# A change to a kernel

A Trainium2 kernel in Tile. Each change is traced through the code before it is run; then its result is given, and at the end why.

## The inputs

From the reference program:

~~~python
D_MODEL = 1024
BATCH = 1
SEQ = 512
DEPTH = 2
GRID_W = 64
CTX_LEN = 256
N_MIXERS = 2
HEAD_DIM = 64
NORM_EPS = 1e-6
ATTN_SCALE = HEAD_DIM ** -0.5
A_HEADS = 16
A_KV_HEADS = 4
A_GROUP = A_HEADS // A_KV_HEADS
A_WIDTH = A_HEADS * HEAD_DIM
A_KV_WIDTH = A_KV_HEADS * HEAD_DIM
A_IN = 2 * A_WIDTH + 2 * A_KV_WIDTH
ROPE_THETA = 10000.0
ROPE_AXIS_DIM = HEAD_DIM // 2
ROPE_HALF = ROPE_AXIS_DIM // 2
Q_BLOCK = 128
B_HEADS = 16
B_WIDTH = B_HEADS * HEAD_DIM
B_IN = 4 * B_WIDTH
WIN_R = 8
WIN_C = 16
N_A_LAYERS = (DEPTH + N_MIXERS - 1) // N_MIXERS
N_B_LAYERS = DEPTH // N_MIXERS
DEPTH_2 = 1
M_HEADS = 4
M_HEAD_DIM = 256
M_WIDTH = M_HEADS * M_HEAD_DIM
M_CHUNK = 64
CONV_WIDTH = 4
N_HEADS = 8
N_KV_GROUPS = 2
N_HPG = N_HEADS // N_KV_GROUPS
N_HEAD_DIM = 64
N_WIDTH = N_HEADS * N_HEAD_DIM
N_KV_WIDTH = N_KV_GROUPS * N_HEAD_DIM
CMP_BLOCK = 32
CMP_STRIDE = 16
CMP_HIDDEN = 128
SEL_BLOCK = 64
SEL_TOPK = 16
WINDOW = 512
ROPE_THETA_2 = 500000.0
ROPE_DIM = N_HEAD_DIM // 4
def setup_inputs(seed=0):
    out = dict(first_inputs(seed))
    for name, value in second_inputs(seed + 1).items():
        if name != "x":
            out[name + "_2"] = value
    return out
def setup_inputs(seed=0):
    import zlib
    import numpy as np
    out = dict(_drawn_inputs(seed))
    spreads = {}
    factors = {'ctx': 2.834,
     'norm_g': 8.0,
     'b_mod': 8.0,
     'a_q_norm_g': 8.0,
     'a_k_norm_g': 8.0,
     'b_rpb': 8.0,
     'final_norm_g': 2.75,
     'norm_g_2': 3.229,
     'conv_q_b_2': 64.0,
     'conv_k_b_2': 64.0,
     'b_igate_2': 200.0,
     'mh_norm_g_2': 6.322,
     'cmp_pos_k_2': 8.0,
     'cmp_w1_k_2': 3.198,
     'cmp_w2_k_2': 3.309,
     'cmp_pos_v_2': 7.344,
     'b_nsa_gate_2': 8.0}
    for name, (base, spread) in spreads.items():
        noise = np.random.default_rng([zlib.crc32(name.encode()), seed]).standard_normal(out[name].shape)
        drawn = base * np.exp(spread * noise) if base else spread * noise
        out[name] = __import__('jax').numpy.asarray(drawn.astype(out[name].dtype))
    for name, factor in factors.items():
        out[name] = (out[name] * factor).astype(out[name].dtype)
    return out
~~~

## The kernel

This version passes the check below. Parts that the changes do not touch are left out, as marked.

~~~python
import math
from contextlib import ExitStack
import numpy as np
import concourse.bass as bass
import concourse.tile as tile
from concourse import mybir
from concourse._compat import with_exitstack
F32 = mybir.dt.float32
F32R = mybir.dt.float32r
I32 = mybir.dt.int32
AF = mybir.ActivationFunctionType
ALU = mybir.AluOpType
AX = mybir.AxisListType
PSUM = bass.MemoryType.PSUM
T, LC, D = 512, 256, 1024
NT = T + LC
KC = D // 128
EPS = 1e-6
NEG = -1e30
SEGS = ((0, T, 0), (T, NT, 1))
VEC = {}
# ... lines 22 to 41 left out
        lo, hi = CST[name]
# ... lines 43 to 49 left out
    half = np.arange(8, dtype=np.float32)
# ... lines 51 to 59 left out
    for qt in range(4):
# ... lines 61 to 63 left out
    row, col = (tok % 8).astype(np.float32), (tok // 8).astype(np.float32)
# ... lines 65 to 69 left out
    qc, ms = p // 8, []
    for i, k0, n in ((0, 0, 24), (1, 8, 32), (3, 40, 24)):
# ... lines 72 to 78 left out
P_OFF = {}
_n = 0
for _name, _w in (("m_q", 1024), ("m_k", 1024), ("m_v", 1024), ("m_o", 1024), ("m_z", 1024), ("m_i", 4), ("m_f", 4),
                  ("n_q", 512), ("n_kc", 128), ("n_vc", 128), ("n_ks", 128), ("n_vs", 128), ("n_kw", 128),
# ... lines 83 to 94 stand in the diff
    def run(self):
        self.setup()
# ... lines 97 to 110 stand in the diff
    def v(self, name, i=0, n=1):
        lo, _ = VEC[name]
        return self.vec[:, lo + i:lo + i + n]
    def c(self, name):
        lo, hi = CST[name]
        p0 = CPART[name]
        return self.csts[p0][:, lo - p0:hi - p0]
# ... lines 118 to 123 left out
    def setup(self):
# ... lines 125 to 128 left out
        self.x0 = []
# ... lines 130 to 140 left out
        th = self.const.tile([128, KC, 2], F32, name="cth")
        nc.scalar.activation(th, self.cT, AF.Tanh, scale=0.5)
        nc.vector.scalar_tensor_tensor(cs[:, :, 0:2], th, 1.0, self.cT, op0=ALU.add, op1=ALU.mult)
# ... lines 144 to 154 stand in the diff
            for r in range(2):
                for q in range(4):
                    k = 4 * r + q
                    nc.tensor.matmul(p[32 * q:32 * q + 32, :256], self.cs[:, k, :], w[:, k, :], start=r == 0,
                                     stop=r == 1, tile_position=(0, 32 * q))
            ev = self.wp.tile([128, 256], F32, name="modev", tag="modev", bufs=1)
            nc.scalar.copy(ev, p[:, :256])
            pm = self.pt()
            for i in range(2):
                nc.tensor.matmul(pm[:, 2 * i:2 * i + 2], ev[:, i * 128:(i + 1) * 128], self.c("sel"), start=True,
                                 stop=True)
            nc.vector.tensor_tensor(self.mod[l][:, 2 * j:2 * j + 2, :],
                                    pm[:, 0:4].rearrange("p (a b) -> p a b", a=2),
                                    self.vec[:, lo + 2 * j:lo + 2 * j + 2].unsqueeze(2).to_broadcast([128, 2, 2]),
                                    op=ALU.add)
            if j == 7:
                nlo, nhi = VEC[f"ng{l}"]
# ... lines 172 to 177 stand in the diff
        return self.mod[l][:, 16 + k, w:w + 1]
    def rsqrt(self, pool, ms, n, name):
        nc = self.nc
        p = ms.shape[0]
        v = pool.tile([128, n], F32, name=name + "v", tag="rsv", bufs=2)[:p]
        nc.vector.tensor_scalar(v, ms, EPS, None, op0=ALU.add)
        y = pool.tile([128, n], F32, name=name, tag=name, bufs=2)[:p]
        yi = y.bitcast(I32)
        nc.vector.tensor_scalar(yi, v.bitcast(I32), 1, None, op0=ALU.logical_shift_right)
        nc.vector.tensor_scalar(yi, yi, -1, 0x5F3759DF, op0=ALU.mult, op1=ALU.add)
# ... lines 188 to 221 stand in the diff
        for k in range(KC):
# ... lines 223 to 229 stand in the diff
                if lo >= n:
                    continue
                nc.scalar.activation(hh[:, lo:hi], t[:, lo:hi], AF.Identity, bias=self.sh(l, k, w),
                                     scale=self.G[l][:, k, w:w + 1])
                nc.gpsimd.tensor_scalar(t[:, lo:hi], t[:, lo:hi], self.G[l][:, k, w:w + 1], self.sh(l, k, w),
                                        op0=ALU.mult, op1=ALU.add)
            nc.vector.tensor_tensor(hl, t, hh.bitcast(F32), op=ALU.subtract)
            hs.append((hh, hl))
        return hs
    def wload(self, name, col, n, nk=KC):
        nc = self.nc
        w2 = self.a[name].rearrange("(k p) n -> p k n", p=128)
        raw = self.wp.tile([128, KC, 256], F32, name="raw", tag="raw", bufs=self.wbufs[0])[:, :nk, :n]
# ... lines 243 to 251 stand in the diff
    def mm3(self, out, w, hs, lo, hi):
# ... lines 253 to 260 left out
    def mm3t(self, out, w, hs, tok, n0=0, n=None):
        wh, wl = w
        mm = self.nc.tensor.matmul
        nk = len(hs)
        sl = slice(n0, None if n is None else n0 + n)
        for k in range(nk):
            xh, xl = hs[k]
            mm(out, tok(xh), wh[:, k, sl], start=k == 0, stop=False)
            mm(out, tok(xh), wl[:, k, sl], start=False, stop=False)
            mm(out, tok(xl), wh[:, k, sl], start=False, stop=k == nk - 1)
    def silu2(self, pool, dst, ps, n):
        th = pool.tile([128, n], F32, name="th", tag="tmp", bufs=4)
        self.nc.scalar.activation(th, ps, AF.Tanh, scale=0.5)
        self.nc.vector.scalar_tensor_tensor(dst, th, 1.0, ps, op0=ALU.add, op1=ALU.mult)
# ... lines 275 to 287 left out
            self.nc.gpsimd.dma_start(dst[s * 64:(s + 1) * 64], hl[h * 64:(h + 1) * 64, s, :n])
# ... lines 289 to 300 stand in the diff
        nc.vector.reciprocal(rc, sm)
        dg = pool.tile([128, 128], F32, name="dg", tag="dg", bufs=3)
        nc.vector.tensor_scalar(dg, self.ident, rc, gain, op0=ALU.mult, op1=ALU.mult)
        return dg
# ... lines 305 to 322 left out
    def keys_a(self, la, hs, w, KD):
        nc = self.nc
        kg = la.tile([128, NT], F32, name="kg", tag="tmp", bufs=4)
        sq = la.tile([128, NT], F32, name="sq", tag="tmp", bufs=4)
        for lo, hi, _ in SEGS:
            p = self.pj()
            self.mm3(p[:, :hi - lo], w, hs, lo, hi)
            nc.scalar.activation(kg[:, lo:hi], p[:, :hi - lo], AF.Copy, scale=self.v("kg"))
            nc.scalar.activation(sq[:, lo:hi], p[:, :hi - lo], AF.Square)
# ... lines 332 to 345 stand in the diff
        nc.vector.tensor_tensor(hl[:, 1], kg, hl[:, 0].bitcast(F32), op=ALU.subtract)
        for h in range(2):
            kd = la.tile([128, 2, NT], F32R, name="KD", tag="KD", bufs=3)
            self.dup(kd, hl, h)
            KD.append(kd)
    def layer_a(self):
        nc, tc = self.nc, self.tc
# ... lines 353 to 370 stand in the diff
            V = la.tile([128, 6, 256], F32, name="Va")
            self.keys_a(la, hs, self.half(wk, 0), KD)
            w = self.wload("a_w_in", 1280, 256)
            for i in range(6):
# ... lines 375 to 390 stand in the diff
                    p = self.pj()
                    self.mm3(p[:, :hi - lo], w, hs, lo, hi)
                    nc.scalar.activation(qg[:, lo:hi], p[:, :hi - lo], AF.Copy, scale=self.v("qg"))
# ... lines 394 to 397 left out
                rs = la.tile([128, 2, 12], F32, name="rs", tag="rs", bufs=2)
# ... lines 399 to 401 left out
                hl = la.tile([128, 2, NT], F32R, name="hl", tag="hl", bufs=1)
                nc.scalar.copy(hl[:, 0], qg)
                nc.vector.tensor_tensor(hl[:, 1], qg, hl[:, 0].bitcast(F32), op=ALU.subtract)
# ... lines 405 to 433 stand in the diff
                    for b in range(nb):
                        for h in range(2):
                            nc.tensor.matmul(o[h * 64:(h + 1) * 64, :128], V[:, k0 // 128 + b, kv * 64:(kv + 1) * 64],
# ... lines 437 to 443 stand in the diff
            for c in range(8):
                if c % 2 == 0:
                    raw = self.wload("a_w_out", c * 128, 256)
# ... lines 447 to 450 left out
                for lo, hi, s in SEGS:
                    p = self.pj()
                    self.mm3(p[:, :hi - lo], w, os_, lo, hi)
                    nc.vector.scalar_tensor_tensor(x1[s], p[:, :hi - lo], self.gate(0, c, s), xr[:, lo:hi],
                                                   op0=ALU.mult, op1=ALU.add)
                nc.sync.dma_start(self.xsave[c], x1[0])
# ... lines 457 to 465 stand in the diff
        for k, t in enumerate(chunks):
            hh = self.hp.tile([128, n], F32R, name=f"Hh{k}", tag=f"Hh{k}", bufs=1)
            hl = self.hp.tile([128, n], F32R, name=f"Hl{k}", tag=f"Hl{k}", bufs=1)
# ... lines 469 to 474 left out
    def layer_b(self):
        nc, tc = self.nc, self.tc
        VTOK = (None, 64, 192, 320, 512, 640)
        KEYS = ((0, 192), (64, 256), (192, 256), (320, 192))
        BLK = (((0, 64, 0, 0), (64, 128, 0, 1), (192, 128, 0, 4), (320, 128, 0, 5)),
# ... lines 480 to 489 stand in the diff
                for u in range(2):
                    for q in range(2):
                        nc.gpsimd.tensor_copy(e[:, u, q * 64:(q + 1) * 64], hs[k][u][:, q * 448:q * 448 + 64])
                edge.append((e[:, 0], e[:, 1]))
            OZ = []
            BM = [lb.tile([128, 640], F32, name=f"BM{i}") for i in range(2)]
# ... lines 496 to 516 stand in the diff
                    self.mm3(p[:, :hi - lo], w, hs, lo, hi)
                    nc.scalar.copy(hl[:, 0, lo:hi], p[:, :hi - lo])
                    nc.vector.tensor_tensor(hl[:, 1, lo:hi], p[:, :hi - lo], hl[:, 0, lo:hi].bitcast(F32),
                                            op=ALU.subtract)
# ... lines 521 to 527 stand in the diff
                nc.scalar.activation(hl[:, 0], p, AF.Copy, scale=0.125)
                nc.vector.scalar_tensor_tensor(hl[:, 1], p, 0.125, hl[:, 0].bitcast(F32), op0=ALU.mult,
                                               op1=ALU.subtract)
# ... lines 531 to 541 stand in the diff
                                      bass.AP(tensor=self.a["rpb"].tensor,
                                              offset=self.a["rpb"].offset + 2 * j * 8 * 376 + (15 - u) * 8,
                                              ap=[[376, 8], [8 * 376, 2], [1, 256]]))
                for h in range(2):
                    for c0, n, r0 in ((0, 192, 64), (192, 256, 0), (448, 192, 0)):
                        nc.gpsimd.tensor_tensor(BM[h][:, c0:c0 + n], rb[:, h, r0:r0 + n], mnb[:, c0:c0 + n],
                                                op=ALU.add)
                for qt in range(4):
                    k0, nl = KEYS[qt]
# ... lines 551 to 557 stand in the diff
                                nc.tensor.matmul(s[:, lo:hi], q, KD[:, h, u, c0:c0 + hi - lo], start=u == 0,
                                                 stop=u == 1)
                        P = lb.tile([128, 512], F32, name="Pb", tag="Pb", bufs=3)[:, :nk]
                        mx = lb.tile([128, 6], F32, name="mxb", tag="mxb", bufs=4)
# ... lines 562 to 573 left out
                    for b, (_, n, s0, vt) in enumerate(BLK[qt]):
                        for h in range(2):
                            hc = (2 * (j % 2) + h) * 64
                            nc.tensor.matmul(o[h * 64:(h + 1) * 64, :128], V[s0:s0 + n, vt, hc:hc + 64],
# ... lines 578 to 584 stand in the diff
            for c in range(8):
                if c % 2 == 0:
                    raw = self.wload("b_w_out", c * 128, 256)
# ... lines 588 to 593 left out
                nc.vector.scalar_tensor_tensor(x2.rearrange("p (r c) -> p c r", r=8),
                                               p.rearrange("p (c r) -> p c r", r=8), self.gate(1, c, 0),
                                               xr.rearrange("p (c r) -> p c r", r=8), op0=ALU.mult,
                                               op1=ALU.add)
# ... lines 598 to 606 stand in the diff
            nc.vector.tensor_tensor(t, t, ms[:, 4:8], op=ALU.mult)
# ... lines 608 to 615 stand in the diff
            nc.vector.scalar_tensor_tensor(x, x, self.v("fg", k), R[:, :T], op0=ALU.mult, op1=ALU.mult)
            t = hp.tile([128, T], F32, name="ht", tag="tmp", bufs=4)
# ... lines 618 to 621 left out
            nc.vector.scalar_tensor_tensor(hl, t, self.v("ng2", k), hh.bitcast(F32), op0=ALU.mult, op1=ALU.subtract)
            hs.append((hh, hl))
# ... lines 624 to 633 stand in the diff
            self.gates(lm, zp, hs)
            ya = self.mlstm(lm, zp, hs)
        with tc.tile_pool(name="ln", bufs=1) as ln:
            yb = self.nsa(ln, zp, hs)
        with tc.tile_pool(name="lf", bufs=1) as lf:
            self.merge(lf, zp, hs, ya, yb)
    def gates(self, lm, zp, hs):
        nc = self.nc
        w2 = self.a["w_in_2"].rearrange("(k p) n -> p k n", p=128)
        raw = self.wp.tile([128, KC, 256], F32, name="raw", tag="raw", bufs=self.wbufs[0])[:, :, :96]
        hi = self.wp.tile([128, KC, 256], F32R, name="whi", tag="whi", bufs=self.wbufs[1])[:, :, :96]
        lo = self.wp.tile([128, KC, 256], F32R, name="wlo", tag="wlo", bufs=self.wbufs[1])[:, :, :96]
# ... lines 646 to 653 stand in the diff
        nc.sync.dma_start(gb, self.a["gb"])
# ... lines 655 to 663 left out
        pm = self.pt()
# ... lines 665 to 671 left out
        nc.scalar.activation(t, t, AF.Exp, scale=-1.0)
        nc.scalar.activation(t, t, AF.Ln, bias=1.0)
# ... lines 674 to 681 left out
        pm = self.pt()
# ... lines 683 to 696 left out
        nc.scalar.activation(u, p, AF.Identity, bias=self.v(cb, c), scale=self.v(cw, 24 + c))
# ... lines 698 to 702 left out
        nc.scalar.activation(th, u, AF.Tanh, scale=0.5)
        nc.vector.scalar_tensor_tensor(dst, th, 1.0, u, op0=ALU.add, op1=ALU.mult)
    def mlstm(self, lm, zp, hs):
# ... lines 706 to 708 left out
        ya = []
        for hd in range(4):
# ... lines 711 to 726 left out
            for c in range(2):
# ... lines 728 to 732 left out
                p = self.pj()
                self.mm3(p, self.half(wz, c), hs, 0, T)
# ... lines 735 to 741 stand in the diff
            gm = lm.tile([128, T], F32, name="gm", tag="gm", bufs=2)
            nc.scalar.activation(ng, pg[:, :T], AF.Copy, scale=-1.0)
            nc.gpsimd.tensor_tensor(gm.rearrange("p (a b) -> p a b", a=4), ng.rearrange("p (a b) -> p a b", a=4),
                                    self.c("causT").unsqueeze(1).to_broadcast([128, 4, 128]), op=ALU.add)
# ... lines 746 to 752 stand in the diff
                nc.scalar.activation(dd[:, t0:t0 + 128], gm[:, t0:t0 + 128], AF.Exp, bias=self.ccol[:, j, hd:hd + 1])
# ... lines 754 to 780 left out
            nb = lm.tile([128, 4], F32, name="nb", tag="nb", bufs=2)
# ... lines 782 to 787 left out
                    nc.tensor.transpose(pts[c][:, i * 128:(i + 1) * 128], num[:, i, c * 128:(c + 1) * 128], self.ident)
# ... lines 789 to 794 stand in the diff
        nc = self.nc
        pi = pool.tile([128, T], I32, name="posi", tag="tmp", bufs=4)
# ... lines 797 to 833 left out
            w = self.wp.tile([128, 16, 128], F32, name="raw", tag="raw", bufs=self.wbufs[0])
# ... lines 835 to 849 left out
        pm = self.pt()
# ... lines 851 to 854 left out
    def nsa(self, ln, zp, hs):
# ... lines 856 to 864 left out
        kcT = vc = None
        for u, wname in ((0, "cmp_w1_k"), (1, "cmp_w1_v")):
# ... lines 867 to 871 left out
            pm = self.pt()
            if u == 0:
                for h in range(2):
# ... lines 875 to 886 stand in the diff
            p = self.pj()
# ... lines 888 to 898 left out
        w2 = self.a["w_in_2"].rearrange("(k p) n -> p k n", p=128)
        raw = self.wp.tile([128, KC, 256], F32, name="raw", tag="raw", bufs=self.wbufs[0])
        hi = self.wp.tile([128, KC, 256], F32R, name="whi", tag="whi", bufs=self.wbufs[1])
# ... lines 902 to 909 stand in the diff
            self.mm3t(p[:, :256], (hi, lo), hs, lambda x: x[:, i * 128:(i + 1) * 128])
            nc.scalar.copy(V[:, i, :], p[:, :256])
        gc = ln.tile([128, 24], F32, name="gc0")
        nc.vector.tensor_scalar(gc, self.gn[:, 0, :], self.c("rowv"), None, op0=ALU.mult)
        yb = []
        for j in range(4):
# ... lines 916 to 923 left out
            t = ln.tile([128, T], F32, name="qt", tag="tmp", bufs=4)
# ... lines 925 to 929 left out
            Q = ln.tile([128, 2, T], F32R, name="Q", tag="Q", bufs=2)
# ... lines 931 to 936 left out
            for qt in range(4):
                qs = slice(qt * 128, (qt + 1) * 128)
                nk = (qt + 1) * 128
# ... lines 940 to 946 stand in the diff
                    P, dg = self.nsa_probs(ln, s[:, :31], mcmp[:, qt, :], 31, gate)
                    units.append((h, vc[:31, g * 64:(g + 1) * 64], self.turn(ln, P, dg, [(0, 31, 0)])[:31, 0, :]))
# ... lines 949 to 955 stand in the diff
                        P, dg = self.nsa_probs(ln, s[:, :nk], caus[:, 512 - nk:], nk,
                                               self.gn[:, qt, hd * 3 + 1 + br:hd * 3 + 2 + br])
# ... lines 958 to 961 left out
                for h in range(2):
                    us = [u for u in units if u[0] == h]
# ... lines 964 to 969 stand in the diff
        nc = self.nc
        P = ln.tile([128, 512], F32, name="P", tag="P", bufs=3)[:, :n]
        mx = ln.tile([128, 4], F32, name="mx", tag="mx", bufs=4)
# ... lines 973 to 975 left out
        nc.scalar.activation(P, P, AF.Exp, bias=mx[:, 1:2], scale=0.125, accum_out=mx[:, 2:3])
        nc.vector.reciprocal(mx[:, 3:4], mx[:, 2:3])
        dg = ln.tile([128, 128], F32, name="dg", tag="dg", bufs=3)
        nc.vector.tensor_scalar(dg, self.ident, mx[:, 3:4], gate, op0=ALU.mult, op1=ALU.mult)
        return P, dg
    def merge(self, lf, zp, hs, ya, yb):
# ... lines 982 to 1003 left out
        for c in range(8):
# ... lines 1005 to 1014 left out
            nc.gpsimd.tensor_tensor(ta, ta, tb, op=ALU.add)
            hh = lf.tile([128, T], F32R, name="mgh", tag=f"mgh{c}")
# ... lines 1017 to 1022 stand in the diff
# ... lines 1023 to 1036 left out
        s1 = lf.tile([128, 4], F32, name="s1")
        nc.vector.tensor_reduce(s1, ss, axis=AX.X, op=ALU.add)
# ... lines 1039 to 1045 left out
    def mm3t_add(self, out, w, hs, tok):
        wh, wl = w
        mm = self.nc.tensor.matmul
        nk = len(hs)
        for k in range(nk):
            xh, xl = hs[k]
# ... lines 1052 to 1060 stand in the diff
    I = {k: np.asarray(v) for k, v in inp.items()}
# ... lines 1062 to 1109 left out
~~~

## The check

Each version is built for the chip and then run in the instruction-level simulator with its race detector on. The run must end, and the outputs must be finite and agree with the reference within bounds. A version can fail by a data race, a semaphore race, a deadlock, NaN or inf, wrong values, a read of memory that it has not written, or a refusal by the build. The simulator fills memory that was never written with NaN and refuses most reads of bytes that still belong to an earlier tile. Tile gives a tile its slot at its first write; tiles of one tag take their slots in the order in which the code first writes them, while other ready work may be reordered; a deadlock over slots is found when the kernel is built. The race detector takes semaphore waits and drains, with what follows from them, as order. Queue order serves between TensorE's matmuls and transposes, except in the row-tile case below; on another engine it does not order a compute instruction's write after an earlier compute instruction's read, whatever the distance. It also counts as data races, when nothing orders them, two engines on one PSUM bank and 32-partition quadrant, reads included; two matmuls from different row tiles of one tiling mode into one bank and quadrant; and two Pool instructions in which different Q7 cores both read or both write the same 16 partitions, the cores being counted from each operand's start partition. A wait on an engine's compute instruction covers its earlier compute instructions. Most reads of SBUF or PSUM bytes last written under another tensor's name are refused, padding included.

## Change 1, to the kernel above

~~~diff
--- before.py
+++ after.py
@@ -83,12 +83,13 @@
                   ("n_vw", 128), ("n_g", 24), ("n_z", 512), ("g_a", 1024), ("g_b", 1024)):
     P_OFF[_name] = _n
     _n += _w
+MODS = [(0, i) for i in range(8, 12)] + [(1, i) for i in range(12)]
+PB = [(2, 3, 2, 1), (2, 3, 2, 1), (2, 3, 2, 1)]
 class Net:
-    def __init__(self, ctx, tc, a, out):
-        self.ctx, self.tc, self.nc, self.a, self.out = ctx, tc, tc.nc, a, out
+    def __init__(self, ctx, tc, a, out, dbg=None):
+        self.ctx, self.tc, self.nc, self.a, self.out, self.dbg = ctx, tc, tc.nc, a, out, dbg
         self.const = ctx.enter_context(tc.tile_pool(name="const", bufs=1))
         self.xp = ctx.enter_context(tc.tile_pool(name="xp", bufs=1))
-        self.ps = ctx.enter_context(tc.tile_pool(name="ps", bufs=1, space=PSUM))
         self.wide = True
         dram = ctx.enter_context(tc.tile_pool(name="dr", bufs=1, space=bass.MemoryType.DRAM))
         self.xsave = dram.tile([KC, 128, T], F32, name="xsave")
@@ -97,14 +98,19 @@
         self.layer_a()
         self.layer_b()
         self.second()
+    def probe(self, name, ap):
+        if self.dbg and name in self.dbg:
+            if ap.dtype == F32R:
+                ap = ap.bitcast(F32)
+            self.nc.sync.dma_start(self.dbg[name], ap)
     def pj(self):
-        return self.ps.tile([128, 512], F32, name="pj", tag="pj", bufs=2)
+        return self.ps.tile([128, 512], F32, name="pj", tag="pj", bufs=self.pb[0])
     def pt(self):
-        return self.ps.tile([128, 512], F32, name="pt", tag="pt", bufs=1)
-    def s2(self):
-        return self.ps.tile([128, 1024], F32, name="s2", tag="s2", bufs=2)
+        return self.ps.tile([128, 512], F32, name="pt", tag="pt", bufs=self.pb[2])
+    def s1(self):
+        return self.ps.tile([128, 512], F32, name="s1", tag="s1", bufs=self.pb[1])
     def po(self):
-        return self.ps.tile([128, 512], F32, name="po", tag="po", bufs=1)
+        return self.ps.tile([128, 512], F32, name="po", tag="po", bufs=self.pb[3])
     def xpair(self, k):
         return (self.xp.tile([128, T], F32, name=f"C{k}", tag=f"C{k}"),
                 self.xp.tile([128, LC], F32, name=f"D{k}", tag=f"D{k}"))
@@ -144,11 +150,11 @@
         self.cs = cs
         self.mod = [self.const.tile([128, 24, 2], F32, name=f"mod{l}") for l in range(2)]
         self.G = [self.const.tile([128, 8, 2], F32, name=f"G{l}") for l in range(2)]
-    def modulation(self, l):
+    def modulation(self, l, js):
         nc = self.nc
         wm = self.a["w_mod"][l].rearrange("(k p) n -> p k n", p=128)
         lo = VEC[f"bm{l}"][0]
-        for j in range(12):
+        for j in js:
             w = self.wp.tile([128, KC, 256], F32, name="raw", tag="raw", bufs=self.wbufs[0])
             nc.sync.dma_start(w, wm[:, :, j * 256:(j + 1) * 256])
             p = self.pj()
@@ -172,6 +178,7 @@
                 nc.vector.scalar_tensor_tensor(self.G[l], self.mod[l][:, 8:16, :], 1.0,
                                                self.vec[:, nlo:nhi].unsqueeze(2).to_broadcast([128, 8, 2]),
                                                op0=ALU.add, op1=ALU.mult)
+        self.probe(f"mod{l}", self.mod[l])
     def sh(self, l, k, w):
         return self.mod[l][:, k, w:w + 1]
     def gate(self, l, k, w):
@@ -188,34 +195,35 @@
         t = pool.tile([128, n], F32, name=name + "t", tag="rst", bufs=2)[:p]
         for _ in range(3):
             nc.vector.tensor_tensor(t, y, v, op=ALU.mult)
-            nc.vector.tensor_tensor(t, t, y, op=ALU.mult)
-            nc.vector.tensor_scalar(t, t, -0.5, 1.5, op0=ALU.mult, op1=ALU.add)
-            nc.vector.tensor_tensor(y, y, t, op=ALU.mult)
+            nc.vector.scalar_tensor_tensor(t, t, -0.5, y, op0=ALU.mult, op1=ALU.mult)
+            nc.vector.scalar_tensor_tensor(y, t, 1.5, y, op0=ALU.add, op1=ALU.mult)
         return y
     def stat_begin(self):
-        return self.s2()
-    def stat_add(self, st, sq, k, n):
+        return self.s1(), self.s1()
+    def stat_add(self, st, sq, k):
         q, r = k % 4, k // 4
-        for lo in range(0, n, 512):
-            hi = min(n, lo + 512)
-            self.nc.tensor.matmul(st[32 * q:32 * q + 32, lo:hi], self.ones32, sq[:, lo:hi], start=r == 0, stop=r == 1,
-                                  tile_position=(0, 32 * q))
-    def stat_ms(self, pool, st, n):
-        nc = self.nc
-        ev = pool.tile([128, n], F32, name="stev", tag="tmp", bufs=4)
-        for lo in range(0, n, 512):
-            hi = min(n, lo + 512)
-            nc.scalar.copy(ev[:, lo:hi], st[:, lo:hi])
+        self.nc.tensor.matmul(st[32 * q:32 * q + 32, :sq.shape[1]], self.ones32, sq, start=r == 0, stop=r == 1,
+                              tile_position=(0, 32 * q))
+    def stat_ms(self, pool, sts, ns):
+        nc = self.nc
         pm = self.pt()
-        for i in range(n // 128):
-            nc.tensor.matmul(pm[:, i:i + 1], ev[:, i * 128:(i + 1) * 128], self.c("ones"), start=True, stop=True)
-        return pm[:, :n // 128]
-    def bcast(self, cols, n):
-        R = self.s2()
-        for i in range(n // 128):
+        c = 0
+        for st, n in zip(sts, ns):
+            ev = pool.tile([128, NT], F32, name="stev", tag="tmp", bufs=4)[:, :n]
+            nc.scalar.copy(ev, st[:, :n])
+            for i in range(n // 128):
+                nc.tensor.matmul(pm[:, c:c + 1], ev[:, i * 128:(i + 1) * 128], self.c("ones"), start=True, stop=True)
+                c += 1
+        return pm[:, :c]
+    def bcast(self, cols):
+        R = self.s1()
+        n = cols.shape[1]
+        for i in range(n):
             self.nc.tensor.matmul(R[:, i * 128:(i + 1) * 128], cols[:, i:i + 1].to_broadcast([128, 128]), self.ident,
                                   start=True, stop=True)
-        return R
+        return R[:, :n * 128]
+    def bcast2(self, r):
+        return self.bcast(r[:, 0:4]), self.bcast(r[:, 4:6])
     def hsplit(self, hp, xs, R, l, n):
         nc = self.nc
         hs = []
@@ -223,7 +231,7 @@
             t = hp.tile([128, n], F32, name="ht", tag="tmp", bufs=4)
             for lo, hi, w in SEGS:
                 if lo < n:
-                    nc.vector.tensor_tensor(t[:, lo:hi], xs[k][w], R[:, lo:hi], op=ALU.mult)
+                    nc.vector.tensor_tensor(t[:, lo:hi], xs[k][w], R[w], op=ALU.mult)
             hh = self.hp.tile([128, n], F32R, name=f"Hh{k}", tag=f"Hh{k}", bufs=1)
             hl = self.hp.tile([128, n], F32R, name=f"Hl{k}", tag=f"Hl{k}", bufs=1)
             for lo, hi, w in SEGS:
@@ -243,9 +251,15 @@
         nc.sync.dma_start(raw, w2[:, :, col:col + n])
         hi = self.wp.tile([128, KC, 256], F32R, name="whi", tag="whi", bufs=self.wbufs[1])[:, :nk, :n]
         lo = self.wp.tile([128, KC, 256], F32R, name="wlo", tag="wlo", bufs=self.wbufs[1])[:, :nk, :n]
-        nc.scalar.copy(hi, raw)
-        nc.vector.tensor_tensor(lo, raw, hi.bitcast(F32), op=ALU.subtract)
+        self.wsplit(raw, hi, lo)
         return hi, lo
+    def wsplit(self, raw, hi, lo):
+        nc = self.nc
+        nk = raw.shape[1]
+        for k in range(0, nk, nk // 2):
+            s = slice(k, k + nk // 2)
+            nc.scalar.copy(hi[:, s], raw[:, s])
+            nc.vector.tensor_tensor(lo[:, s], raw[:, s], hi[:, s].bitcast(F32), op=ALU.subtract)
     @staticmethod
     def half(w, i):
         return tuple(x[:, :, i * 128:(i + 1) * 128] for x in w)
@@ -289,12 +303,6 @@
     def dup(self, dst, hl, h):
         for s in range(2):
             self.nc.gpsimd.dma_start(dst[s * 64:(s + 1) * 64], hl[h * 64:(h + 1) * 64])
-    def probs(self, pool, src, n, scale, nb, gain):
-        nc = self.nc
-        P = pool.tile([128, 768], F32, name="P", tag="P", bufs=3)[:, :n]
-        sm = pool.tile([128, 1], F32, name="sm", tag="sm", bufs=4)
-        nc.scalar.activation(P, src, AF.Exp, bias=nb, scale=scale, accum_out=sm)
-        return P, self.diag(pool, sm, gain)
     def diag(self, pool, sm, gain):
         nc = self.nc
         rc = pool.tile([128, 1], F32, name="rc", tag="rc", bufs=4)
@@ -332,14 +340,14 @@
         pm = self.pt()
         self.head_stat(pm, 0, sq, NT)
         r = self.rsqrt(la, pm[:, :12], 12, "rk")
-        R = self.s2()
+        R = self.s1(), self.s1()
         for i in range(6):
             for h in range(2):
-                nc.tensor.matmul(R[h * 64:(h + 1) * 64, i * 128:(i + 1) * 128],
+                nc.tensor.matmul(R[i // 4][h * 64:(h + 1) * 64, i % 4 * 128:(i % 4 + 1) * 128],
                                  r[:, 2 * i + h:2 * i + h + 1].to_broadcast([128, 64]), self.ident,
                                  start=True, stop=True)
-        for lo, hi, _ in SEGS:
-            nc.vector.tensor_tensor(kg[:, lo:hi], kg[:, lo:hi], R[:, lo:hi], op=ALU.mult)
+        for lo, hi, w in SEGS:
+            nc.vector.tensor_tensor(kg[:, lo:hi], kg[:, lo:hi], R[w][:, :hi - lo], op=ALU.mult)
         self.rope(la, kg[:, :T], self.c("cos"), self.c("sin"), _QUAD_SWAP16, T)
         hl = la.tile([128, 2, NT], F32R, name="hl", tag="hl", bufs=1)
         nc.scalar.copy(hl[:, 0], kg)
@@ -353,18 +361,21 @@
         ones32 = self.const.tile([128, 32], F32, name="ones32")
         nc.vector.memset(ones32, 1.0)
         self.ones32 = ones32
-        with tc.tile_pool(name="wa", bufs=1) as wp, tc.tile_pool(name="la", bufs=1) as la, \
+        with tc.tile_pool(name="psa", bufs=1, space=PSUM) as self.ps, tc.tile_pool(name="wa", bufs=1) as wp, tc.tile_pool(name="la", bufs=1) as la, \
                 tc.tile_pool(name="ha", bufs=1) as hp:
-            self.hp, self.wp, self.wbufs = hp, wp, (2, 2)
-            self.modulation(0)
+            self.hp, self.wp, self.wbufs, self.pb = hp, wp, (2, 2), PB[0]
+            self.modulation(0, range(8))
             st = self.stat_begin()
             for k in range(KC):
                 sq = la.tile([128, NT], F32, name="sq", tag="tmp", bufs=4)
                 for lo, hi, w in SEGS:
                     nc.scalar.activation(sq[:, lo:hi], self.x0[k][w], AF.Square)
-                self.stat_add(st, sq, k, NT)
-            r = self.rsqrt(la, self.stat_ms(la, st, NT), 6, "rx")
-            hs = self.hsplit(la, self.x0, self.bcast(r, NT), 0, NT)
+                    self.stat_add(st[w], sq[:, lo:hi], k)
+            r = self.rsqrt(la, self.stat_ms(la, st, (T, LC)), 6, "rx")
+            hs = self.hsplit(la, self.x0, self.bcast2(r), 0, NT)
+            for k in range(KC):
+                self.probe(f"h0h{k}", hs[k][0])
+                self.probe(f"h0l{k}", hs[k][1])
             self.cload(la, "cos")
             wk = self.wload("a_w_in", 1024, 256)
             KD = []
@@ -375,16 +386,13 @@
                 p = self.pj()
                 self.mm3t(p[:, :256], w, hs, lambda x: x[:, i * 128:(i + 1) * 128])
                 nc.scalar.copy(V[:, i, :], p[:, :256])
+            self.probe("Va", V)
             OZ = []
-            for j in range(8):
-                if j == 2:
-                    self.keys_a(la, hs, self.half(self.wload("a_w_in", 1024, 256), 1), KD)
-                if j == 4:
-                    self.modulation(1)
+            wq, wz, QS, ZS = {}, {}, {}, {}
+            def qproj(j):
                 if j % 2 == 0:
-                    rq = self.wload("a_w_in", j * 128, 256)
-                    rz = self.wload("a_w_in", 1536 + j * 128, 256)
-                w = self.half(rq, j % 2)
+                    wq[j] = self.wload("a_w_in", j * 128, 256)
+                w = self.half(wq[j - j % 2], j % 2)
                 qg = la.tile([128, NT], F32, name="qg", tag="tmp", bufs=4)
                 sq = la.tile([128, NT], F32, name="sq", tag="tmp", bufs=4)
                 for lo, hi, _ in SEGS:
@@ -405,29 +413,50 @@
                 Q = la.tile([128, 2, NT], F32R, name="Q", tag="Q", bufs=2)
                 for h in range(2):
                     self.stack(Q[:, h], hl, h, NT)
-                w = self.half(rz, j % 2)
+                QS[j] = (Q, rs)
+            def zproj(j):
+                if j % 2 == 0:
+                    wz[j] = self.wload("a_w_in", 1536 + j * 128, 256)
+                w = self.half(wz[j - j % 2], j % 2)
                 z = self.xpair(j)
                 for lo, hi, u in SEGS:
                     p = self.pj()
                     self.mm3(p[:, :hi - lo], w, hs, lo, hi)
                     self.silu2(la, z[u], p[:, :hi - lo], hi - lo)
+                ZS[j] = z
+            def att(j):
+                Q, rs = QS[j]
+                z = ZS[j]
                 kv = j // 2
                 for qt in range(6):
                     nk = NT if qt < 4 else LC
                     k0 = 0 if qt < 4 else T
                     PTs = []
+                    sc = self.s1()
                     for h in range(2):
-                        s = self.s2()
-                        for u in range(2):
-                            for lo in range(0, nk, 512):
-                                hi = min(nk, lo + 512)
-                                nc.tensor.matmul(s[:, lo:hi], Q[:, h, qt * 128:(qt + 1) * 128],
-                                                 KD[kv][:, u, k0 + lo:k0 + hi], start=u == 0, stop=u == 1)
-                        mx = la.tile([128, 2], F32, name="mx", tag="mx", bufs=4)
-                        nc.vector.tensor_reduce(mx[:, 0:1], s[:, :nk], axis=AX.X, op=ALU.max)
+                        P = la.tile([128, NT], F32, name="P", tag="P", bufs=3)
+                        mx = la.tile([128, 6], F32, name="mx", tag="mx", bufs=4)
+                        parts = []
+                        if qt < 4:
+                            parts.append((self.s1(), 0, T))
+                        parts.append((sc[:, h * LC:(h + 1) * LC], T, NT))
+                        for i, (s, lo, hi) in enumerate(parts):
+                            for u in range(2):
+                                nc.tensor.matmul(s, Q[:, h, qt * 128:(qt + 1) * 128], KD[kv][:, u, lo:hi],
+                                                 start=u == 0, stop=u == 1)
+                            nc.vector.tensor_reduce(mx[:, i:i + 1], s, axis=AX.X, op=ALU.max)
                         i = 2 * qt + h
-                        nc.vector.tensor_tensor(mx[:, 1:2], mx[:, 0:1], rs[:, 1, i:i + 1], op=ALU.mult)
-                        P, dg = self.probs(la, s[:, :nk], nk, rs[:, 0, i:i + 1], mx[:, 1:2], 0.5)
+                        if qt < 4:
+                            nc.vector.tensor_scalar(mx[:, 2:3], mx[:, 0:1], mx[:, 1:2], rs[:, 1, i:i + 1],
+                                                    op0=ALU.max, op1=ALU.mult)
+                        else:
+                            nc.vector.tensor_tensor(mx[:, 2:3], mx[:, 0:1], rs[:, 1, i:i + 1], op=ALU.mult)
+                        for u, (s, lo, hi) in enumerate(parts):
+                            nc.scalar.activation(P[:, lo - k0:hi - k0], s, AF.Exp, bias=mx[:, 2:3],
+                                                 scale=rs[:, 0, i:i + 1], accum_out=mx[:, 3 + u:4 + u])
+                        if qt < 4:
+                            nc.vector.tensor_tensor(mx[:, 3:4], mx[:, 3:4], mx[:, 4:5], op=ALU.add)
+                        dg = self.diag(la, mx[:, 3:4], 0.5)
                         PTs.append(self.turn(la, P, dg, [(b * 128, 128, 0) for b in range(nk // 128)]))
                     o = self.po()
                     nb = nk // 128
@@ -437,7 +466,21 @@
                                              PTs[h][:, b, :], start=b == 0, stop=b == nb - 1)
                     zz = z[qt // 4][:, qt % 4 * 128:(qt % 4 + 1) * 128]
                     nc.vector.tensor_tensor(zz, o[:, :128], zz, op=ALU.mult)
-                OZ.append(z)
+            def extra(j):
+                for l, i in MODS[2 * j:2 * j + 2]:
+                    self.modulation(l, (i,))
+            qproj(0)
+            zproj(0)
+            for j in range(8):
+                if j == 2:
+                    self.keys_a(la, hs, self.half(self.wload("a_w_in", 1024, 256), 1), KD)
+                if j < 7:
+                    qproj(j + 1)
+                att(j)
+                if j < 7:
+                    zproj(j + 1)
+                extra(j)
+            OZ = [ZS[j] for j in range(8)]
             os_ = self.osplit(OZ, NT)
             st = self.stat_begin()
             self.x1 = []
@@ -457,9 +500,9 @@
                 sq = la.tile([128, NT], F32, name="sq", tag="tmp", bufs=4)
                 for lo, hi, w in SEGS:
                     nc.scalar.activation(sq[:, lo:hi], x1[w], AF.Square)
-                self.stat_add(st, sq, c, NT)
+                    self.stat_add(st[w], sq[:, lo:hi], c)
                 self.x1.append(x1)
-            self.r1 = self.rsqrt(self.const, self.stat_ms(la, st, NT), 6, "r1")
+            self.r1 = self.rsqrt(self.const, self.stat_ms(la, st, (T, LC)), 6, "r1")
     def osplit(self, chunks, n):
         nc = self.nc
         res = []
@@ -480,10 +523,12 @@
                ((0, 128, 0, 1), (128, 128, 0, 2), (256, 128, 0, 4), (384, 128, 0, 5)),
                ((0, 128, 0, 2), (128, 128, 0, 3), (256, 128, 0, 4), (384, 128, 0, 5)),
                ((0, 128, 0, 3), (128, 64, 64, 0), (192, 128, 0, 4), (320, 128, 0, 5)))
-        with tc.tile_pool(name="wb", bufs=1) as wp, tc.tile_pool(name="lb", bufs=1) as lb, \
+        with tc.tile_pool(name="psb", bufs=1, space=PSUM) as self.ps, tc.tile_pool(name="wb", bufs=1) as wp, tc.tile_pool(name="lb", bufs=1) as lb, \
                 tc.tile_pool(name="hb", bufs=1) as hp:
-            self.hp, self.wp, self.wbufs, self.wide = hp, wp, (1, 3), False
-            hs = self.hsplit(lb, self.x1, self.bcast(self.r1, NT), 1, NT)
+            self.hp, self.wp, self.wbufs, self.wide, self.pb = hp, wp, (1, 3), False, PB[1]
+            hs = self.hsplit(lb, self.x1, self.bcast2(self.r1), 1, NT)
+            for k in range(KC):
+                self.probe(f"h1h{k}", hs[k][0])
             edge = []
             for k in range(KC):
                 e = self.xp.tile([128, 2, 128], F32R, name=f"D{k}", tag=f"D{k}")
@@ -496,21 +541,23 @@
             BMC = ((0, 192), (192, 256), (192, 256), (448, 192))
             self.cload(lb, "mnb")
             mnb = self.c("mnb")
-            for j in range(8):
+            wk, wq, wz, VS, QS, ZS = {}, {}, {}, {}, {}, {}
+            def vproj(j):
+                rv = self.wload("b_w_in", 2048 + j * 128, 256)
+                V = lb.tile([128, 6, 256], F32, name="Vb", tag="Vb", bufs=1)
+                for i in range(6):
+                    p = self.pj()
+                    if i == 0:
+                        self.mm3t(p[:, :256], rv, edge, lambda x: x)
+                    else:
+                        self.mm3t(p[:, :256], rv, hs, lambda x: x[:, VTOK[i]:VTOK[i] + 128])
+                    nc.scalar.copy(V[:, i, :], p[:, :256])
+                VS[j // 2] = V
+            def kqproj(j):
                 if j % 2 == 0:
-                    rv = self.wload("b_w_in", 2048 + j * 128, 256)
-                    V = lb.tile([128, 6, 256], F32, name="Vb", tag="Vb", bufs=1)
-                    for i in range(6):
-                        p = self.pj()
-                        if i == 0:
-                            self.mm3t(p[:, :256], rv, edge, lambda x: x)
-                        else:
-                            self.mm3t(p[:, :256], rv, hs, lambda x: x[:, VTOK[i]:VTOK[i] + 128])
-                        nc.scalar.copy(V[:, i, :], p[:, :256])
-                    rk = self.wload("b_w_in", 1024 + j * 128, 256)
-                    rq = self.wload("b_w_in", j * 128, 256)
-                    rz = self.wload("b_w_in", 3072 + j * 128, 256)
-                w = self.half(rk, j % 2)
+                    wk[j] = self.wload("b_w_in", 1024 + j * 128, 256)
+                    wq[j] = self.wload("b_w_in", j * 128, 256)
+                w = self.half(wk[j - j % 2], j % 2)
                 hl = lb.tile([128, 2, NT], F32R, name="hl", tag="hl", bufs=1)
                 for lo, hi, _ in SEGS:
                     p = self.pj()
@@ -521,7 +568,7 @@
                 KD = lb.tile([128, 2, 2, NT], F32R, name="KD", tag="KD", bufs=1)
                 for h in range(2):
                     self.dup(KD[:, h], hl, h)
-                w = self.half(rq, j % 2)
+                w = self.half(wq[j - j % 2], j % 2)
                 hl = lb.tile([128, 2, NT], F32R, name="hl", tag="hl", bufs=1)[:, :, :T]
                 p = self.pj()
                 self.mm3(p, w, hs, 0, T)
@@ -531,11 +578,19 @@
                 Q = lb.tile([128, 2, T], F32R, name="Q", tag="Q", bufs=2)
                 for h in range(2):
                     self.stack(Q[:, h], hl, h, T)
-                w = self.half(rz, j % 2)
+                QS[j] = (Q, KD)
+            def zproj(j):
+                if j % 2 == 0:
+                    wz[j] = self.wload("b_w_in", 3072 + j * 128, 256)
+                w = self.half(wz[j - j % 2], j % 2)
                 z = self.xp.tile([128, T], F32, name=f"C{j}", tag=f"C{j}")
                 p = self.pj()
                 self.mm3(p, w, hs, 0, T)
                 self.silu2(lb, z, p, T)
+                ZS[j] = z
+            def att(j):
+                Q, KD = QS[j]
+                z, V = ZS[j], VS[j // 2]
                 rb = lb.tile([128, 2, 256], F32, name="rb", tag="rb", bufs=2)
                 for u in range(16):
                     nc.sync.dma_start(rb[u * 8:(u + 1) * 8],
@@ -551,7 +606,7 @@
                     nk = nl + LC
                     PTs = []
                     for h in range(2):
-                        s = self.s2()
+                        s = self.s1()
                         q = Q[:, h, qt * 128:(qt + 1) * 128]
                         for lo, hi, c0 in ((0, nl, k0), (nl, nk, T)):
                             for u in range(2):
@@ -578,7 +633,18 @@
                                              PTs[h][s0:s0 + n, b, :], start=b == 0, stop=b == 3)
                     zz = z[:, qt * 128:(qt + 1) * 128]
                     nc.vector.tensor_tensor(zz, o[:, :128], zz, op=ALU.mult)
-                OZ.append((z,))
+            vproj(0)
+            kqproj(0)
+            zproj(0)
+            for j in range(8):
+                if j < 7:
+                    if j % 2 == 1:
+                        vproj(j + 1)
+                    kqproj(j + 1)
+                att(j)
+                if j < 7:
+                    zproj(j + 1)
+            OZ = [(ZS[j],) for j in range(8)]
             os_ = self.osplit(OZ, T)
             st = self.stat_begin()
             self.x2 = []
@@ -598,9 +664,9 @@
                 for u, g in ((0, 1.0), (1, self.v("fg", c))):
                     sq = lb.tile([128, NT], F32, name="sq", tag="tmp", bufs=4)[:, :T]
                     nc.scalar.activation(sq, x2, AF.Square, scale=g)
-                    self.stat_add(st[:, u * T:(u + 1) * T], sq, c, T)
+                    self.stat_add(st[u], sq, c)
                 self.x2.append(x2)
-            ms = self.stat_ms(lb, st, 2 * T)
+            ms = self.stat_ms(lb, st, (T, T))
             r = self.rsqrt(self.const, ms[:, 0:4], 4, "r2")
             t = self.const.tile([128, 4], F32, name="ms2")
             nc.vector.tensor_tensor(t, r, r, op=ALU.mult)
@@ -608,8 +674,8 @@
             self.r2 = (r, self.rsqrt(self.const, t, 4, "r2b"))
     def hsplit2(self, hp):
         nc = self.nc
-        R = self.bcast(self.r2[0], T)
-        R2 = self.bcast(self.r2[1], T)
+        R = self.bcast(self.r2[0])
+        R2 = self.bcast(self.r2[1])
         hs = []
         for k in range(KC):
             x = self.x2[k]
@@ -624,10 +690,11 @@
         return hs
     def second(self):
         nc, tc = self.nc, self.tc
+        self.ps = self.ctx.enter_context(tc.tile_pool(name="psc", bufs=1, space=PSUM))
         zp = self.ctx.enter_context(tc.tile_pool(name="zp", bufs=1))
         self.wp = self.ctx.enter_context(tc.tile_pool(name="wc", bufs=1))
         self.hp = self.ctx.enter_context(tc.tile_pool(name="hc", bufs=1))
-        self.wbufs, self.wide = (2, 2), False
+        self.wbufs, self.wide, self.pb = (2, 2), False, PB[2]
         with tc.tile_pool(name="lm", bufs=1) as lm:
             hs = self.hsplit2(lm)
             self.hs2 = hs
@@ -646,8 +713,7 @@
         nc.gpsimd.memset(raw, 0.0)
         for c, name, n in ((0, "m_i", 4), (32, "m_f", 4), (64, "n_g", 24)):
             nc.sync.dma_start(raw[:, :, c:c + n], w2[:, :, P_OFF[name]:P_OFF[name] + n])
-        nc.scalar.copy(hi, raw)
-        nc.vector.tensor_tensor(lo, raw, hi.bitcast(F32), op=ALU.subtract)
+        self.wsplit(raw, hi, lo)
         p = self.pj()
         self.mm3(p[:96, :], (hi, lo), hs, 0, T)
         gb = self.const.tile([128, 2], F32, name="gb")
@@ -735,7 +801,7 @@
                 self.silu2(lm, z, p, T)
                 nc.vector.scalar_tensor_tensor(z, to, 1.0, z, op0=ALU.add, op1=ALU.mult)
                 Z.append(z)
-            pg = self.s2()
+            pg = self.s1()
             nc.tensor.matmul(pg[:, :T], self.ident[0:4, hd:hd + 1].to_broadcast([4, 128]), self.g4, start=True,
                              stop=True)
             ng = lm.tile([128, T], F32, name="ng", tag="ng", bufs=2)
@@ -746,7 +812,7 @@
             PT = lm.tile([128, 4, T], F32, name="mPT", tag="mPT", bufs=1)
             for j in range(4):
                 t0 = 128 * j
-                s = self.s2()
+                s = self.s1()
                 for c in range(2):
                     nc.tensor.matmul(s[:, t0:T], k[:, c, t0:t0 + 128], q[:, c, t0:T], start=c == 0, stop=c == 1)
                 dd = lm.tile([128, T], F32, name="dd", tag="dd", bufs=2)
@@ -789,6 +855,7 @@
             for c in range(2):
                 nc.vector.scalar_tensor_tensor(Z[c], pts[c], mg[:, 2 * hd + c:2 * hd + c + 1], Z[c], op0=ALU.mult,
                                                op1=ALU.mult)
+                self.probe(f"ya{2 * hd + c}", Z[c])
                 ya.append((Z[c],))
         return ya
     def rope_tables(self, pool):
@@ -875,12 +942,14 @@
                     nc.tensor.matmul(pm[h * 64:(h + 1) * 64, :64], cw[:, 0, :], hT, start=True, stop=True)
                 kcT = ln.tile([128, 64], F32, name="kcT")
                 nc.vector.tensor_copy(kcT, pm[:, :64])
+                self.probe("kcT", kcT)
             else:
                 for g in range(2):
                     nc.tensor.matmul(pm[:32, g * 64:(g + 1) * 64], hT[:, g * 32:(g + 1) * 32], cw[:, 1, :],
                                      start=True, stop=True)
                 vc = ln.tile([32, 128], F32, name="vc")
                 nc.vector.tensor_copy(vc, pm[:32, :128])
+                self.probe("vc", vc)
         KD = []
         for name in ("n_ks", "n_kw"):
             w = self.wload("w_in_2", P_OFF[name], 128)
@@ -902,8 +971,7 @@
         lo = self.wp.tile([128, KC, 256], F32R, name="wlo", tag="wlo", bufs=self.wbufs[1])
         for i, name in enumerate(("n_vs", "n_vw")):
             nc.sync.dma_start(raw[:, :, i * 128:(i + 1) * 128], w2[:, :, P_OFF[name]:P_OFF[name] + 128])
-        nc.scalar.copy(hi, raw)
-        nc.vector.tensor_tensor(lo, raw, hi.bitcast(F32), op=ALU.subtract)
+        self.wsplit(raw, hi, lo)
         V = ln.tile([128, 4, 256], F32, name="Vn")
         for i in range(4):
             p = self.pj()
@@ -940,7 +1008,7 @@
                 units = []
                 for h in range(2):
                     hd = 2 * j + h
-                    s = self.s2()
+                    s = self.s1()
                     nc.tensor.matmul(s[:, :31], qr[h * 64:(h + 1) * 64, qs],
                                      kcT[h * 64:(h + 1) * 64, g * 32:g * 32 + 31], start=True, stop=True)
                     gate = gc[:, hd * 3:hd * 3 + 1] if qt == 0 else self.gn[:, qt, hd * 3:hd * 3 + 1]
@@ -949,7 +1017,7 @@
                 for br in range(2):
                     for h in range(2):
                         hd = 2 * j + h
-                        s = self.s2()
+                        s = self.s1()
                         for u in range(2):
                             nc.tensor.matmul(s[:, :nk], Q[:, h, qs], KD[2 * br + g][:, u, :nk], start=u == 0,
                                              stop=u == 1)
@@ -964,6 +1032,7 @@
                     for i, (_, vv, pp) in enumerate(us):
                         nc.tensor.matmul(o[h * 64:(h + 1) * 64, :128], vv, pp, start=i == 0, stop=i == len(us) - 1)
                 nc.vector.tensor_tensor(z[:, qs], o[:, :128], z[:, qs], op=ALU.mult)
+            self.probe(f"yb{j}", z)
             yb.append((z,))
         return yb
     def nsa_probs(self, ln, s, mask, n, gate):
@@ -1017,6 +1086,7 @@
             nc.scalar.activation(hh, ta, AF.Copy, scale=0.5)
             hl = lf.tile([128, T], F32R, name="mgl", tag=f"tg_b{c}")
             nc.vector.scalar_tensor_tensor(hl, ta, 0.5, hh.bitcast(F32), op0=ALU.mult, op1=ALU.subtract)
+            self.probe(f"mgh{c}", hh)
             mg.append((hh, hl))
         fgb = lf.tile([128, D], F32, name="fgb")
         nc.sync.dma_start(fgb, bass.AP(tensor=self.a["fg2"].tensor, offset=self.a["fg2"].offset,
@@ -1052,9 +1122,10 @@
             mm(out, tok(xh), wh[:, k, :], start=False, stop=False, skip_group_check=True)
             mm(out, tok(xh), wl[:, k, :], start=False, stop=False, skip_group_check=True)
             mm(out, tok(xl), wh[:, k, :], start=False, stop=k == nk - 1, skip_group_check=True)
-def _build(tc, a, out):
+def _build(tc, a, out, dbg=None):
     with ExitStack() as ctx:
-        Net(ctx, tc, a, out).run()
+        net = Net(ctx, tc, a, out, dbg)
+        net.run()
 def _cols(v):
     return np.ascontiguousarray(np.asarray(v).reshape(-1, 128).T)
 def _layout(inp):
~~~

### Trace

1. The hunks in order.
 - Globals: `MODS` (16 pairs) and `PB` (three tuples). `Net` gains `dbg`. The shared PSUM pool is dropped from `__init__`.
 - PSUM helpers: `pj`, `pt`, `s1`, `po` take their counts from `self.pb`. The two-bank `s2` becomes the one-bank `s1`.
 - `modulation(l, js)`: partial column groups, tags `raw`, `modev`, `pj`, `pt`.
 - `rsqrt`: four vector operations per Newton round become three.
 - Statistics and broadcast: `stat_begin`, `stat_add`, `stat_ms`, `bcast`, `bcast2` now use two `s1` tiles. `hsplit` indexes `R[w]`.
 - `wsplit`: the hi/lo split is done in two halves of k.
 - `keys_a`: `R` becomes two tiles.
 - `layer_a`: own PSUM pool, and `qproj`, `zproj`, `att`, `extra` in a skewed order. Weight tags `raw`, `whi`, `wlo` have counts (2, 2).
 - `layer_b`: the same skew, with `vproj`, `kqproj`, `zproj`, `att`; tags `Vb`, `KD`, `hl` have one slot each.
 - `second`, `gates`, `mlstm`, `nsa`, `merge`: `s2` to `s1`, `wsplit`, and probes.

2. PSUM space. `pj` 2, `s1` 3, `pt` 2, `po` 1: eight tiles of 512 fp32, 2 KiB each. The Trainium skill's PSUM page gives 8 banks of 2 KiB per partition, so 16 KiB is exactly full. Layers A and B open their pools in `with`, and `second` opens its own afterwards, so they do not overlap. It fits.

3. `modulation`. `self.modulation(0, range(8))` covers columns 0 to 15 of `mod[0]`, that is the shift and the scale. `if j == 7` builds `G[0]` from `8:16`, all written by then. `MODS[2 * j:2 * j + 2]` gives (0,8),(0,9) for j=0, (0,10),(0,11) for j=1 and (1,0),(1,1) for j=2; j=7 takes (1,10),(1,11). Gate columns 16 to 23 of layer 0 are complete after j=1, before the output projection. Does the probe read partly written `mod`? `if self.dbg and name in self.dbg` is false, since `dbg=None`.

4. `rsqrt`. Old: y(1.5 - 0.5·y²v). New: t = y·v, then t·(-0.5)·y, then (t + 1.5)·y. The two agree.

5. Statistics. `st[w]` receives columns `lo:hi` as a tile starting at column 0, widths 512 and 256. For each quadrant q, k=q starts and k=q+4 stops. `first_mm` clears one bank in the written quadrants only, and each quadrant holds a single group. `stat_ms` writes 4+2 columns of `pm`; layer B writes 4+4. `bcast2` yields widths 512 and 256, matching `xs[k][w]`. Slots of `s1`: two for `st`; the first broadcast takes the third, and the second waits for `st`, which `stat_ms` has already evacuated. No cycle here.

6. `att` in layer A. For qt=0 the first-write order is `s1` for h=0, `sc`, then `s1` for h=1: three slots. `sc` holds two 256-column halves of one bank. The h=0 group is complete before the h=1 `start=u == 0`, so clearing the bits loses no partial sum, and Tile orders the same-bank reads. For qt of 4 or 5 only `sc` is used, with `lo - k0` = 0 and `hi - k0` = 256. Each `mx` column read was written: `mx[:, 4:5]` only when qt<4. The max of the two parts is multiplied by `rs[:, 1, ...]` as before. The values hold.

7. Weight slots in layer A, tags `whi` and `wlo`, two slots each by `self.wbufs ... = ... (2, 2)`. Loads in code order:
 - `wk` takes slot 1. `keys_a` on half 0 is its last use.
 - The V weight takes slot 2, released after six projections.
 - `qproj(0)`: `wq[0]` takes slot 1. `zproj(0)`: `wz[0]` takes slot 2.
 - j=0: `qproj(1)` and `zproj(1)` are the last readers of `wq[0]` and `wz[0]`. `extra(0)` takes only `raw`.
 - j=1: `qproj(2)` loads `wq[2]` into slot 1, and after `att(1)`, `zproj(2)` loads `wz[2]` into slot 2.
 - j=2: the first statement is `self.keys_a(la, hs, self.half(self.wload("a_w_in", 1024, 256), 1), KD)`, which needs a third `whi` and `wlo`.

8. Is either slot free at that load? `qproj(3)` is called after it, through `if j < 7: qproj(j + 1)`, and uses `self.half(wq[j - j % 2], j % 2)`, that is `wq[2]` half 1. So `wq[2]` is still to be read. `zproj(3)`, after `att(2)`, reads `wz[2]` half 1. Both slots are live past this load. The code before the change loaded the second key weight at the top of j=2, before that iteration's q and z loads, when the previous pair had no reader left.

9. Could reordering run `qproj(3)` first and release `wq[2]`? Its first work is `p = self.pj()` and `self.mm3(...)` into tag `pj`. `keys_a` also begins with `p = self.pj()` and `self.mm3(p[:, :hi - lo], w, hs, lo, hi)` on the new weight. Tiles of one tag are first written in code order, so the `pj` tiles of `keys_a` must be written before those of `qproj(3)`. The chain is:
 - the matmul of `keys_a` into `pj` needs the new `whi`/`wlo`;
 - the new `whi`, first written by `nc.scalar.copy(hi[:, s], raw[:, s])`, needs the release of `wq[2]` or `wz[2]`;
 - the release of `wq[2]` needs the matmuls of `qproj(3)`;
 - those need a `pj` tile first written after the `pj` tiles of `keys_a`.
 The other exit, `wz[2]`, needs `zproj(3)`, whose `pj` tiles come later still. The `tmp` tag has the same order: `kg` and `sq` of `keys_a` before `qg` and `sq` of `qproj(3)`. The cycle is closed, and no schedule avoids it. The second `pj` slot does not help, because the order of first writes binds, not the count.

10. `wsplit` does not open it. It splits the work by k inside one tile of 8 k-chunks (4+4); the slot is still taken whole at the first write.

11. Layer B, briefly. `whi` has three slots: rv0, wk0 and wq0, then wz0 takes rv0's. At j=1 the loads rv2, wk2 and wq2 follow the last readers `kqproj(1)` and `zproj(1)`, and wz2 follows rv2's last use. `Vb` has one slot, and `vproj(2)` stands before `att(1)`, which reads `VS[0]`. `att(1)` shows no `pj` use in its printed lines, so it can run ahead and release `Vb`; `KD` is alike. Some lines of `att` are left out, so this is not settled, but it comes after layer A.

12. The rest. `gates` and `nsa` use `wsplit` on eight chunks. The `s1` calls there need at most 512 columns: `pg[:, :T]`, `s[:, t0:T]`, `s[:, :nk]` with nk up to 512. These fit one bank.

13. Weighing. The one certain fault is the load for the second key pair at j=2, which wants a third live weight in a two-slot tag, while the readers that would free a slot are queued behind `keys_a` on `pj`. Slots are resolved when the kernel is built, so the forecast is a deadlock reported there, ahead of any value or race. The `Vb` question of layer B ranks below it as merely possible.

Verdict before the run: it deadlocks (chance of passing: 4 in 100).

### Result

The version deadlocked.

~~~text
DeadlockException: Deadlock detected!
Tile Hh0_5266 (needed by I-5268, InstTensorCopy from kernel.py::514) is waiting for a slot of tag 'Hh0' (without tag= or offset=, a tile's tag is its name) of pool 'ha' (bufs=1); all of that tag's slots are held by Hh0_341.
Tile whi_1983 (needed by I-1985, InstTensorCopy from kernel.py::261) is waiting for a slot of tag 'whi' (without tag= or offset=, a tile's tag is its name) of pool 'wa' (bufs=2); all of that tag's slots are held by whi_1419, whi_1883.
Tile raw_2628 (needed by I-2629, InstDMACopy from kernel.py::159) is waiting for a slot of tag 'raw' (without tag= or offset=, a tile's tag is its name) of pool 'wa' (bufs=2); all of that tag's slots are held by raw_1981, raw_2611.
Tile Hh1_5272 (needed by I-5274, InstTensorCopy from kernel.py::514) is waiting for a slot of tag 'Hh1' (without tag= or offset=, a tile's tag is its name) of pool 'ha' (bufs=1); all of that tag's slots are held by Hh1_351.
If the tiles on a line above must be live at the same time, raise bufs= for their tag or give some of them another tag.
  line 1177, in kernel: with tile.TileContext(nc) as tc:
~~~

## Trying a fix

Steps 7 to 9 found it: whi_1983, waiting at line 261, fits the second key weight, and whi_1419 and whi_1883 the live wq[2] and wz[2]. raw_1981 is its unsplit source, so raw_2628 waits too; the Hh lines wait further downstream. A repair must load it between those two weights.

~~~diff
--- before.py
+++ after.py
@@ -473,9 +473,9 @@
             zproj(0)
             for j in range(8):
-                if j == 2:
-                    self.keys_a(la, hs, self.half(self.wload("a_w_in", 1024, 256), 1), KD)
                 if j < 7:
                     qproj(j + 1)
                 att(j)
+                if j == 1:
+                    self.keys_a(la, hs, self.half(self.wload("a_w_in", 1024, 256), 1), KD)
                 if j < 7:
                     zproj(j + 1)
~~~

After att(1) only wq[2] is live, so the key weight takes the slot that wz[0] left, and wz[2] takes it next. The fourth KD tile needs the slot of KD[0], whose last reader, att(1), already stands before it. No count or space total changes. The remaining risk is layer B, where Vb and KD have one slot and the next projections precede att, and a race or value fault that the deadlock hid. Passing is the likelier outcome. Chance of passing: 77 in 100.

The patched version passed the check.

The run confirms that layer A's weight cycle is gone and that layer B and `second` build and pass the check; the patched version was not run on a chip. The patch cures the fault and keeps the skew. The cause's "must load it between those two weights" is too narrow: by the printed lines, a load after `att(3)` and before `zproj(4)` also finds `wz[2]` with no reader left and still precedes `att(4)`, the first reader. That place was not tried.

## Why change 1 failed

The rule is Tile's slot allocation: a tile takes its slot at its first write, one tag's tiles are first written in code order, and a slot comes free only after the last use of its holder.

The old kernel was safe because it loaded the second key weight at the top of j=2, before that pair's q and z loads and after the previous pair's last readers. The skew moved the new pair's loads ahead of it.

On a chip. The build stops while the instructions are being ordered, so no program exists and nothing reaches a chip.

The trace in hindsight. The trace's forecast was right. Steps 7 to 9 decided it: two slots, two weights live, and `pj` order closing the cycle.

The recount agrees: each tuple of `PB` sums to eight banks, `MODS` has 16 pairs, and `extra(2)` takes (1,0) and (1,1).

Step 11 left layer B open because part of its `att` is left out. The patched version settles it for the check: it keeps one `Vb` slot and calls `vproj(j + 1)` before `att(j)`, and it builds and passes.

To carry over. When a loop is skewed so that projections for j + 1 run ahead, list at each weight load which tiles of its tag still have a later reader. If they fill the tag's slots, check whether each such reader must wait behind the load, through data or through another tag's first-write order.
